# A change to a kernel

A Trainium2 kernel in raw Bass. Each change is traced through the code before it is run; then its result is given, and at the end why.

## The inputs

From the reference program:

~~~python
D_MODEL = 1024
BATCH = 1
SEQ = 256
DEPTH = 2
DEC_BATCH = 8
DEC_SEQ = 4
PAST_LEN = 2048
PAGE_SIZE = 128
POOL_WINDOWS = (2, 4, 8, 16)
N_POOL_GROUPS = len(POOL_WINDOWS)
POOL_GROUP = D_MODEL // 8
POOL_W = N_POOL_GROUPS * POOL_GROUP
POOL_STATE = max(POOL_WINDOWS) - 1
ATT_GROUPS = ((128, 1), (512, 4), (2048, 16))
N_ATT_GROUPS = len(ATT_GROUPS)
HEAD_DIM = 64
HEADS_PER_GROUP = D_MODEL // 128
N_ATT_HEADS = N_ATT_GROUPS * HEADS_PER_GROUP
GROUP_W = HEADS_PER_GROUP * HEAD_DIM
QKV_W = N_ATT_GROUPS * GROUP_W
ATT_OUT_W = GROUP_W
N_BRANCH = 2
IN_COLS = POOL_W + 3 * QKV_W + N_BRANCH * D_MODEL
Q_BLOCK = 128
ALIBI_MAX = 8.0
D_FF = ((8 * D_MODEL // 3 + 255) // 256) * 256
N_EXPERTS = 8
TOP_K = 2
D_FF_EXPERT = 7 * D_MODEL // 2
MOE_BLOCK_ROWS = 512
N_DENSE = (DEPTH + 1) // 2
N_MOE = DEPTH // 2
RMS_EPS = 1e-6
NEG_INF = -1e30
kernel_name = 'hybrid_pool_dilated_attn_decoder_step'
~~~

The reference program's inputs, by name, type and shape:

~~~text
x_prompt: float32 [1, 256, 1024]
x_sample: float32 [8, 4, 1024]
state_pool: float32 [2, 8, 15, 512]
cache_kv_g0: float32 [2, 8, 128, 2, 8, 64]
cache_kv_g1: float32 [2, 8, 512, 2, 8, 64]
cache_kv_g2: float32 [2, 8, 2048, 2, 8, 64]
norm_attn: float32 [2, 1024]
w_in: float32 [2, 1024, 7168]
q_norm: float32 [2, 64]
k_norm: float32 [2, 64]
w_pool: float32 [2, 4, 128, 128]
pool_scale: float32 [2, 512]
w_branch_pool: float32 [2, 512, 1024]
w_branch_attn: float32 [2, 512, 1024]
w_out: float32 [2, 1024, 1024]
norm_ffn: float32 [2, 1024]
w1_dense: float32 [1, 1024, 2816]
w3_dense: float32 [1, 1024, 2816]
w2_dense: float32 [1, 2816, 1024]
router_w: float32 [1, 1024, 8]
router_b: float32 [1, 8]
we_gate: float32 [1, 8, 1024, 3584]
we_up: float32 [1, 8, 1024, 3584]
we_down: float32 [1, 8, 3584, 1024]
~~~

## The kernel

This version passes the check below. Parts that the changes do not touch are left out, as marked.

~~~python
import numpy as np
from contextlib import ExitStack
import concourse.bass as bass
from concourse import mybir
from concourse.alu_op_type import AluOpType as ALU
F32 = mybir.dt.float32
I32 = mybir.dt.int32
U32 = mybir.dt.uint32
F32R = mybir.dt.float32r
ACT = mybir.ActivationFunctionType
AX = mybir.AxisListType
PART = 128
D = 1024
# ... lines 14 to 23 left out
QUAD = 32
POOL_W = 512
PG = POOL_W // PART
IN_COLS = POOL_W + 3 * QKV + 2 * D
# ... lines 28 to 34 left out
NE, FE = 8, 3584
ET = FE // PART
# ... lines 37 to 40 left out
RING = 5
# ... lines 42 to 46 left out
TT = ((0, 128), (128, 128), (256, 32))
SLOTS = 96
SB = SLOTS // QUAD
BLOCKS = 3
EW = (384, 512)
EA = (0, EW[0])
EXTRA = NE * (BLOCKS - 1)
ITEMS = NE + EXTRA
LOW, HIGH = 41216, 11984
SLOPES = np.exp2(-8.0 * np.arange(1, G * H + 1) / (G * H)).astype(np.float32).reshape(G, H)
def shape_constants():
# ... lines 58 to 65 left out
    inv = np.zeros((PART, PG, 16))
    for g, w in enumerate(WINDOWS):
# ... lines 68 to 85 left out
    real = np.stack([np.arange(PART) < n for _, n in TT], axis=1)
# ... lines 87 to 91 left out
def value_steps():
    out, v = [], 0
    for gate, n in enumerate(V_BEHIND):
# ... lines 95 to 99 left out
def chunk_kinds():
    steps = ["W" if kind == "G" else "C" for kind, _ in V_STEPS]
    return ["W"] * N_IN + ["C"] * (N_CACHE // 2) + steps + ["W"] * (KT + N_DENSE)
class Tally:
    def __init__(self, sem, layer, before=0):
        self.sem, self.layer, self.before = sem, layer, before
    def at(self, L, n):
        return self.before + L * self.layer + n
class Banks:
    def __init__(self):
        self.where, self.uses, self.turn = {}, [0] * 8, {}
    def put(self, name, pool=tuple(range(8))):
        n = self.turn.get(pool, 0)
# ... lines 113 to 123 left out
K_STORES = [(g, tt) for g in range(G) for tt in range(3) if (g, tt) != (0, 0)]
def cache_tiles():
    out = [(0, b, 0, b, None) for b in range(BH)]
    for g in (1, 2):
        for t in range(DS):
            out += [(1 + DS * (g - 1) + t, b, g, b, t) for b in range(BH)]
    return out
TILES = cache_tiles()
NT = len(TILES)
NQ = NT // BH
CACHE_SLOTS = 8
def copied_by_act(m):
    left = HB * NT - m
    return left in (8, 7, 6, 5, 4, 2) or left > 11 and m % 2 == 0
FIRST_STEP = 2
def step_tiles(v, part):
# ... lines 140 to 153 stand in the diff
        AFTER.setdefault(_n, []).extend((_kind, _g, tt) for tt in range(3) if (_kind, _g, tt) != ("kt", 0, 0))
MEAN_AT = (14, 18, 22, 26)
SIX, SUMS = (0, 1, 2, 3, 4, 5), (6, 7)
def section_pre():
    return [(("gain", 0), None)] + [(("x", tt, hf), None) for tt in range(3) for hf in range(2)]
def column_job(n):
    return ("z", n) if n < 24 else ("zv", n - 24)
def section_attention():
    js = [(("ssq", 0), None)]
    js += [(("u", c), None) for c in range(PG)]
    for n in range(36):
        if n in (2, 14):
            js.append((("hs", n // 12), SUMS))
        js.append((column_job(n), SIX))
        js += [(job, SIX) for job in AFTER.get(n, [])]
        if n == SCORES_AT:
            js += [(("S", 0, he), SUMS) for he in range(2)]
    for v in range(NU + 1):
        if v + 1 < NU:
            js += [(("S", v + 1, he), UPOOL) for he in range(2)]
        js += [(("kT", 0, m), UKPOOL) for m in step_tiles(v, 0)]
        if v >= 1:
            js.append((("O", v - 1), UPOOL))
        js += [(("kT", 0, m), UKPOOL) for m in step_tiles(v, 1)]
        if v < NU:
            js += [(("T", v, he), UPOOL) for he in range(2)]
    for half in range(HB):
        js.append((("ss", half), ST_BANKS))
        for n in range(0 if half else REST, NT):
            js.append((("kT", half, n), KPOOL))
            if half == 1 and n == PT_AT:
                js += [(("pt", 0), KPOOL), (("pn", 0), KPOOL)]
    js += [(("OS", half), O_BANKS) for half in range(HB)]
    for gate in range(KT):
        for x in range(2):
            js.append(((f"g{gate % 2}", gate // 2 * 2 + x), SIX))
            if (gate, x) == (KT - 1, 0):
                js.append((("ex", 1), KPOOL))
        if gate == 0:
            js += [(("pt", 1), KPOOL), (("pn", 1), KPOOL)]
        elif gate == EX0_GATE:
            js.append((("ex", 0), KPOOL))
    for i in range(KT // 2):
        js += [((name, 2 * i + x), None) for x in range(2) for name in ("pb", "ab")]
    js += [(("wo", c), (c,)) for c in range(KT)]
    return js
def section_dense():
    js = [(("ssq", 1), None)]
    for i in range(FT // 2):
        js += [((name, 2 * i + x), None) for name in ("fa", "fb") for x in range(2)]
    return js + [(("fd", c), None) for c in range(KT)]
def section_moe_prep():
# ... lines 206 to 226 stand in the diff
        b.turn, start = {}, list(b.uses)
        b.where = {}
        for job, pool in section:
            b.put(job, pool or tuple(range(8)))
        out[name] = (dict(b.where), start, [x - y for x, y in zip(b.uses, start)])
    return out
N_GAIN = 2 * KT + PG + 2
N_IN = (IN_COLS - 2 * D) // 256
N_CACHE = 2 * HB * (1 + 2 * BH)
N_MERGE = 3 * KT // 2 + KT // 2
N_ATT = N_IN + N_CACHE + N_MERGE
N_UP, N_DOWN = 2 * (FF // 256), FT // 2
N_DENSE = N_UP + N_DOWN
N_LAYER = N_ATT + N_DENSE
N_EXPERT = 4 * KT + ET // 2
def expert_chunks():
    size = [4 * EW[c // (2 * KT)] if c < 4 * KT else CH for c in range(N_EXPERT)]
    at, out, held = 0, [], []
    for c in list(range(N_EXPERT)) * 2:
        n = size[c] // UNIT
        assert at + n <= UNITS_HELD
        last = max([i for i, (a, k) in enumerate(held) if a < at + n and at < a + k], default=None)
        if len(held) >= N_EXPERT:
            out.append((UNIT * at, size[c], last - N_EXPERT))
# ... lines 251 to 256 left out
C_CACHE, C_MERGE, C_UP, C_DOWN = N_IN, N_IN + N_CACHE, N_ATT, N_ATT + N_UP
# ... lines 258 to 263 left out
C_OF = [c for c, kind in enumerate(KINDS) if kind == "W"]
W_OF = {c: w for w, c in enumerate(C_OF)}
NW_LAYER, NW_ATT = len(C_OF), sum(kind == "W" for kind in KINDS[:N_ATT])
NW = NW_LAYER + NW_ATT
CACHE_ORDER = {c: n for n, c in enumerate(c for c, kind in enumerate(KINDS) if kind == "C")}
CACHE_CHUNK = list(CACHE_ORDER)
W_MERGE, W_BRANCH, W_OUT, W_UP, W_DOWN = N_IN, N_IN + KT, N_IN + 3 * KT // 2, NW_ATT, NW_ATT + N_UP
# ... lines 271 to 274 left out
DMAS = [1] * (N_IN + N_CACHE + KT) + [2] * (KT // 2) + [1] * (KT // 2 + N_DENSE)
# ... lines 276 to 278 left out
def build(nc, io):
# ... lines 280 to 283 left out
    mplans = plan([("prep", section_moe_prep() + section_four(0, UP_BANKS)), ("first", section_moe_item(False, True)),
                   ("steady", section_moe_item(True, True)), ("last", section_moe_item(True, False)),
                   ("extra", section_moe_gather() + section_moe_item(False, False))])
    ctx = ExitStack()
    with ctx:
# ... lines 289 to 293 left out
        def take(n, at=None):
            if at is None:
# ... lines 296 to 322 left out
        pool_at = take(PG * T)
        p_at = take(5 * 768)
        w_pool_at = take(PG * 128)
        w_pool = view(w_pool_at, PG, 128)
# ... lines 327 to 331 left out
        inv_count = view(take(PG * 16), PG, 16)
# ... lines 333 to 343 left out
        router_bias = view(take(NE), NE)
# ... lines 345 to 351 left out
        strips_at = take(PG * UW)
        uflat = view(strips_at, PG, UW)
# ... lines 354 to 367 left out
        poolT = view(pool_at, PG, T)
# ... lines 369 to 374 left out
        pooled = view(p_at + 768 * 3, PG, T)
# ... lines 376 to 378 left out
        u_new = view(p_at + 2112, PG, NS)
# ... lines 380 to 412 left out
        xe_all = view(mtake(NE * KT * SLOTS), NE, KT, SLOTS)
# ... lines 414 to 430 left out
        logits = view(mtake(3 * NE), 3, NE)
# ... lines 432 to 439 left out
        hit1 = view(mtake(3 * NE), 3, NE)
        hit2 = view(mtake(3 * NE), 3, NE)
        gate_a = view(mtake(3 * NE), 3, NE)
        gate_b = view(mtake(3 * NE), 3, NE)
        chosen = view(mtake(3 * NE), 3, NE)
        place_1 = view(mtake(3 * NE), 3, NE)
        slot_of = view(mtake(3 * ITEMS), 3, ITEMS)
        gate_of = view(mtake(3 * ITEMS), 3, ITEMS)
        counts = view(mtake(NE), NE)
# ... lines 449 to 485 left out
        mean_ready = Tally(sem("mean_ready"), 2 * PG)
# ... lines 487 to 516 left out
        y_stored = sem("y_stored")
# ... lines 518 to 522 left out
        combined = sem("all_combined")
# ... lines 524 to 537 left out
            def wait_read(self, e, job):
                b, u = self.where[job]
                e.wait_ge(free[b], self.base(b) + u + 2)
# ... lines 541 to 549 left out
        def item_sec(seq, kind):
            steady, per = mplans["steady"][2], mplans["extra"][2]
            if kind in ("first", "steady"):
                return Sec(mplans[kind][0], (lambda b: moe_start[b] + (seq - 1) * steady[b]) if kind == "steady"
                           else (lambda b: moe_start[b]), mplans[kind][1])
            if kind == "last":
                return Sec(mplans[kind][0], lambda b: moe_start[b] + (NE - 3) * steady[b], mplans[kind][1])
            return Sec(mplans[kind][0], lambda b: moe_start[b] + (NE - 3) * steady[b] - NE * per[b] + seq * per[b],
                       mplans[kind][1])
        def at_item(table, tt, i):
            return table[:, tt, i:i + 1] if isinstance(i, int) else table[:, tt, bass.ds(i, 1)]
        def wait_chunk(e, L, c):
            e.wait_ge(loaded[c % RING], 16 * (L * dmas_until(N_LAYER, c % RING) + dmas_until(c + 1, c % RING)))
        def wait_expert_chunk(e, seq, c):
            e.wait_ge(expert_loaded[c % E_SEMS], 16 * (seq * (N_EXPERT // E_SEMS) + c // E_SEMS + 1))
        def tile_tokens(row, qt):
            return row.rearrange("p (a r) -> p r a", r=2)[:, qt, :]
        def wait_cache_slot(e, L, S, m):
            q = m // BH - CACHE_SLOTS // BH
            if q >= 0:
                half, n = q // NQ, q % NQ
                if n == NQ - 1:
                    S.wait_full(e, ("ss", half))
                else:
                    e.wait_ge(scored.sem, scored.at(L, half * (NQ - 1) + n + 1))
# ... lines 575 to 581 stand in the diff
                with e.Fori(0, EXTRA) as x:
                    flag = e.value_load(flags_i[0:1, 0, bass.ds(x, 1)], min_val=0, max_val=1)
# ... lines 584 to 591 stand in the diff
            for j in range(J):
                h = 2 * j + he
                src = qT.rearrange("p (g j) t -> p g j t", g=G)[p, :, j, at:at + 16]
                e.tensor_copy(q_all.rearrange("p (g j) b t h -> p g j (b t) h", g=G)[p, :, j, :, h], src)\
                    .then_inc(filled.sem, 1)
                one = view(q_one_at, 2 * J * BH * DS * 32)[p, :]
                e.tensor_copy(strided(one, j * BH * DS * 32 + h, (J * BH * DS * 32, 2), (128, BH), (32 + H, DS)),
                              src[:, 1:G].rearrange("p g (b t) -> p g b t", b=BH)).then_inc(filled.sem, 1)
        block = ctx.enter_context(nc.Block())
        @block.sync
        def _(e):
            for tt, (a, n) in enumerate(TT):
                src = io["x_prompt"][0, a:a + n, :] if tt < 2 else io["x_sample"].rearrange("b t d -> (b t) d")
                e.dma_start(x_raw[0:n, tt, :], src).then_inc(small_loaded, 16)
            e.dma_start(view(const_at, const_end - const_at), io["const_a"]).then_inc(small_loaded, 16)
            def send(L, c, parts):
                assert len(parts) == DMAS[c]
                before = L * N_LAYER + c - RING
                if before >= 0:
                    L0, c0 = divmod(before, N_LAYER)
# ... lines 612 to 619 left out
            def send_attention(L):
                for c in range(N_IN):
# ... lines 622 to 641 left out
                for i in range(KT // 2):
                    dst = view(slot(c), 2, 4, 256)
                    send(L, c, [(dst[:, b], columns(io[name][L], 256 * i))
                                for b, name in enumerate(("w_branch_pool", "w_branch_attn"))])
# ... lines 646 to 650 left out
            def send_dense():
                for i in range(FT // 2):
                    for b, name in enumerate(("w1_dense", "w3_dense")):
# ... lines 654 to 666 left out
            e.wait_ge(copied, LAYERS * 16)
            for i in range(K_HOMES):
                e.wait_ge(k_stored[i], LAYERS * 16 * (len(K_STORES) // K_HOMES))
            def send_item(ex, seq):
                down = io["we_down"][0, ex].rearrange("(f p) n -> p f n", p=PART)
                for c in range(N_EXPERT):
                    at, n, last_held = E_CHUNKS[c]
                    if isinstance(seq, int) and seq == 0 and at + n > RING * CH:
                        e.wait_ge(split_used, NW)
                    e.wait_ge(expert_used, seq * N_EXPERT + N_EXPERT + last_held + 1)
                    if c < 4 * KT:
                        g, b, k = c // (2 * KT), c // KT % 2, c % KT
                        dst, src = expert_chunk(c), io[("we_gate", "we_up")[b]][0, ex, 128 * k:128 * (k + 1), 4 * EA[g]:4 * EA[g] + n]
                    else:
                        i = c - 4 * KT
                        dst, src = expert_chunk(c).rearrange("p (f n) -> p f n", f=2), down[:, 2 * i:2 * i + 2, :]
# ... lines 683 to 703 stand in the diff
            done = []
            def signal(r, inc):
                if inc is not None:
                    r.then_inc(inc, 1)
                elif done:
                    r.then_inc(done.pop(0), 1)
            def mm(out, lhsT, rhs, start, stop, inc=None, mixed=False):
                signal(e.matmul(out, lhsT, rhs, start=start, stop=stop, skip_group_check=mixed), inc)
            def mm3(out, lhsT, rhs, start, stop, inc=None):
                for n, (a, b) in enumerate(((0, 0), (0, 1), (1, 0))):
                    mm(out, lhsT[a], rhs[b], start and n == 0, stop and n == 2, inc if n == 2 else None)
            def turn(out, in_, inc=None):
                signal(e.transpose(out, in_, ident[0:in_.shape[0], 0:in_.shape[0]]), inc)
            def ssq(L, S, i):
                S.wait_free(e, ("ssq", i))
                for k in range(KT):
# ... lines 720 to 741 left out
            def project(S, job, w, rhs, n=KT, normed=None, merged=None):
                S.wait_free(e, job)
                for k in range(n):
                    if normed is not None:
                        e.wait_ge(xl_ready.sem, normed + k + 1)
                    if merged is not None:
# ... lines 748 to 751 left out
            for tt, (_, n) in enumerate(TT):
# ... lines 753 to 763 left out
            def attention(L):
# ... lines 765 to 780 left out
                def head_factors(c):
# ... lines 782 to 784 left out
                    for i in range(4):
                        S.wait_free(e, ("bc", c + i))
                    row = c % 12 // 4
                    for i in range(4):
                        p = slice(QUAD * i, QUAD * (i + 1))
                        mm(S.ps(("bc", c + i))[:, 0:T], v_tok[p, 0, 2, 128 * row:128 * (row + 1)],
                           head_rms[p, c // 12, :], True, True, full[S.bank(("bc", c + i))])
# ... lines 792 to 809 left out
                for c in range(PG):
                    column_tile(("u", c), c, xl_ready.at(L, 0) if c == 0 else None)
                for n in range(36):
                    column_tile(column_job(n), PG + n)
                    if 5 <= n < 26 and n % 4 == 1:
                        head_sums(n - 5)
                    for job in AFTER.get(n, []):
                        kind, i = job[0:2]
                        if kind == "bc":
                            if i % 4 == 0:
                                head_factors(i)
                        elif job == ("ut", 0):
                            S.wait_read(e, ("u", PG - 1))
                            turn_rows(job, lambda k: uflat[:, k, 16:16 + SEQ], SEQ - STATE, STATE)
                        elif job == ("ut", 1):
                            turn_rows(job, lambda k: u_new[:, k, :], 0, NS)
                        elif kind == "st":
                            S.wait_free(e, job)
                            e.wait_ge(state_loaded, 16 * (L + 1))
                            for k in range(PG):
                                turn(S.ps(job)[:, 120 * k:120 * (k + 1)], stateraw[0:120, 128 * k:128 * (k + 1)],
                                     full[S.bank(job)] if k == PG - 1 else None)
                        elif kind == "yp":
# ... lines 833 to 836 left out
                        elif kind == "kt":
                            S.wait_read(e, ("bc", 12 + 4 * i + 3))
                            turn_rows(job, lambda k: kT[:, 4 * i + k, :], *TT[job[2]])
                        else:
                            S.wait_read(e, ("zv", 4 * i + 3))
                            turn_rows(job, lambda k: vT[i][:, k, :], *TT[job[2]], strided=i > 0 and job[2] < 2)
                    if n == SCORES_AT:
                        S.wait_read(e, ("bc", 23))
# ... lines 845 to 856 left out
                def values(v):
# ... lines 858 to 862 left out
                    for i, (g, kt) in enumerate(((0, 0), (0, 1), (1, qt), (2, qt))):
# ... lines 864 to 949 left out
                def cache_values(v):
# ... lines 951 to 958 left out
                    for n in range(v % NQ * BH, (v % NQ + 1) * BH):
# ... lines 960 to 962 left out
                        last = n == NT - 1
                        mm(S.ps(job)[32 * b:32 * b + 32], p, tile, False, last, full[S.bank(job)] if last else None, mixed=True)
# ... lines 965 to 972 left out
                for kind, n in V_STEPS:
# ... lines 974 to 979 left out
                    elif n == EX0_GATE:
# ... lines 981 to 990 left out
                for c in range(KT):
# ... lines 992 to 998 left out
                    elif c >= 1:
# ... lines 1000 to 1026 left out
            def turn_tokens(tt, hf):
                job, (a, n) = ("xt", tt, hf), TT[tt]
# ... lines 1029 to 1044 left out
            for tt in range(3):
                job = ("pos", tt)
                P.wait_free(e, job)
                for t2 in range(tt):
                    mm(P.ps(job)[:, 0:NE], ones, chosen[:, t2, :], t2 == 0, False)
                mm(P.ps(job)[:, 0:NE], tri, chosen[:, tt, :], tt == 0, True, full[P.bank(job)])
            P.wait_free(e, ("cnt", 0))
            for tt in range(3):
                mm(P.ps(("cnt", 0))[:, 0:NE], ones, chosen[:, tt, :], tt == 0, tt == 2,
# ... lines 1054 to 1074 left out
            def item(i, seq, kind):
                I = item_sec(seq, kind)
                ahead = kind in ("first", "steady")
                rows = xe_all[:, 0 if kind == "extra" else i]
                if kind == "extra":
                    e.wait_ge(x_hot, 3 * seq + 3)
                    gather(I, 0)
                    gather(I, 1)
                    e.wait_ge(xe_ready, seq + 1)
                def turn_gates(r):
                    job = ("gst", r)
                    I.wait_free(e, job)
                    for tt in range(3):
                        turn(I.ps(job)[:, 128 * tt:128 * (tt + 1)], gated[:, tt, 128 * r:128 * (r + 1)],
                             full[I.bank(job)] if tt == 2 else None)
                def combine(name, tt):
                    for x in range(4):
                        I.wait_free(e, (name, tt, x))
                    for a in range(2):
                        for r in range(SB):
                            for x in range(4):
                                p, job, last = slice(QUAD * x, QUAD * (x + 1)), (name, tt, x), (a, r) == (1, SB - 1)
                                mm(I.ps(job)[:, 0:256], hotT[p, r, tt, :], ye_split[p, a, r, :], (a, r) == (0, 0), last,
                                   full[I.bank(job)] if last else None, mixed=True)
                def turn_hidden(g, r):
                    job, n = ("ht", g, r), EW[g] // 128
                    I.wait_free(e, job)
                    I.wait_read(e, ("eu", g, r))
                    for i in range(n):
                        turn(I.ps(job)[:, 128 * i:128 * (i + 1)], m_h[r][:, 128 * i:128 * (i + 1)],
                             full[I.bank(job)] if i == n - 1 else None)
                def four_columns(g, b, k):
                    c = KT * (2 * g + b) + k
                    wait_expert_chunk(e, seq, c)
# ... lines 1109 to 1117 left out
                def four_outputs(i):
                    c = 4 * KT + i
                    wait_expert_chunk(e, seq, c)
                    w = expert_chunk(c).rearrange("p (f n) -> p f n", f=2)
                    for f in (2 * i, 2 * i + 1):
                        at, x = hidden_place(f)
                        at = 128 * at + QUAD * x
                        for r in range(SB):
                            job, last = ("ed", r // 2), f == ET - 1 and r in (1, 2)
                            for y in range(4):
                                mm(I.ps(job)[QUAD * y:QUAD * (y + 1), 256 * (r % 2):256 * (r % 2 + 1)], hT[:, r, at:at + QUAD],
                                   w[:, f % 2, 256 * y:256 * (y + 1)], (f, r % 2) == (0, 0), f == ET - 1,
                                   full[I.bank(job)] if last and y == 3 else None, mixed=True)
                    done.append(expert_used)
                for k in range(KT):
                    if kind == "first":
                        if k + 2 < KT:
                            gather_four(P, 0, k + 2)
                        P.wait_read(e, ("xa", 0, k))
                    if kind == "steady" and i == 4:
                        item_sec(0, "first").wait_read(e, ("xa", 1, k))
                    four_columns(0, 0, k)
                    if kind == "first":
                        if k == 0:
                            e.wait_ge(m_hot, 6)
                        gather_four(I, 1, k)
                    if k in (1, 3, 5) and kind in ("steady", "last"):
                        if k == 1:
                            for bank in PAIR:
                                I.wait_before(e, bank)
                        combine("cb", k // 2)
                for k in range(KT):
# ... lines 1150 to 1163 stand in the diff
                    I.wait_free(e, ("ed", n))
                for i in range(ET // 2):
                    if i == 6:
# ... lines 1167 to 1175 stand in the diff
                    for tt in range(3):
                        combine("co", tt)
                    assert not done
            through_items(e, item)
            through_extras(e, item)
        @block.scalar
        def _(e):
            def copy(S, job, out, in_):
                S.wait_full(e, job)
                S.freed(e.activation(out, in_, ACT.Copy), job)
            def square(S, name, k):
                S.wait_read(e, (name, k))
                e.activation(work[:, k, :], xT[:, k, :], ACT.Square).then_inc(sq_ready.sem, 1)
            def norm(L, S, i, w, after=None):
                for k in range(KT if i == 0 else 0):
                    if after is not None:
# ... lines 1192 to 1220 left out
            e.dma_start(router[:, :, 0:NE], io["router_w"][0].rearrange("(k p) n -> p k n", p=PART)).then_inc(router_loaded, 16)
            e.dma_start(router_bias, bass.AP(io["router_b"].tensor, io["router_b"].offset, [[0, PART], [1, NE]])).then_inc(router_loaded, 16)
            e.wait_ge(ones_set, 3)
            pre.wait_read(e, ("x", 2, 1))
            def attention(L):
# ... lines 1226 to 1233 left out
                                 accum_out=stats[:, 16 + u:17 + u]).then_inc(exp_ready.sem, 1)
                def scale(u):
                    e.wait_ge(rden_ready.sem, rden_ready.at(L, u + 1))
                    e.activation(probs[u % 4], probs[u % 4], ACT.Copy, scale=stats[:, 32 + u:33 + u]).then_inc(p_first.sem, 1)
                split_high(L, 2)
                for n in range(37):
                    if n % 2 == 0 and n // 2 + 3 < N_IN:
                        split_high(L, n // 2 + 3)
                    c = n - 1
                    if 0 <= c < 24:
                        if c == 20:
                            e.wait_ge(u_stored, 16 * U_STORES * (L + 1))
                        S.wait_full(e, ("z", c))
                        e.activation(head_sq[:, c % KT, :], S.ps(("z", c))[:, 0:T], ACT.Square).then_inc(hsq_ready.sem, 1)
                        S.freed(e.activation(qT[:, c, :] if c < 12 else kT[:, c - 12, :], S.ps(("z", c))[:, 0:T], ACT.Copy),
                                ("z", c))
# ... lines 1250 to 1256 stand in the diff
                        job = ("hs", (c - 13) // 12)
                        S.wait_full(e, job)
                        S.freed(e.activation(head_rms[:, job[1], :], S.ps(job)[:, 0:T], ACT.Sqrt,
                                             bias=eps[:, 0:1], scale=1.0 / HD), job)
                    for job in AFTER.get(c, []):
                        if job[0] == "vt":
                            _, g, tt = job
                            count = TT[tt][1]
                            copy(S, job, v_tok[0:count, tt, g, :], S.ps(job)[0:count])
                def cache_copy(m):
                    if copied_by_act(m):
                        wait_cache_slot(e, L, S, m)
                        copy(S, ("kT", m // NT, m % NT), cacheT[L][m % CACHE_SLOTS], S.ps(("kT", m // NT, m % NT))
                             .rearrange("p (j m) -> p j m", j=J))
                scale(0)
                scale(1)
# ... lines 1273 to 1294 left out
                for n in range(KT):
# ... lines 1296 to 1305 left out
                    elif n == 2:
                        S.wait_read(e, ("yp", PG - 1))
# ... lines 1308 to 1367 left out
            def token_rows(tt, hf):
                n, job = TT[tt][1], ("xt", tt, hf)
                copy(P, job, x_tok[0:n, tt, 512 * hf:512 * (hf + 1)], P.ps(job)[0:n])
            def token_high(tt, hf):
                n, cols = TT[tt][1], slice(512 * hf, 512 * (hf + 1))
# ... lines 1373 to 1395 left out
            def item(i, seq, kind):
                I = item_sec(seq, kind)
                ahead = kind in ("first", "steady")
# ... lines 1399 to 1402 left out
                def hidden_turned(g, r):
                    job = ("ht", g, r)
# ... lines 1405 to 1421 left out
                for r in range(SB):
                    I.wait_read(e, ("gst", r))
# ... lines 1424 to 1426 left out
            through_items(e, item)
            through_extras(e, item)
        @block.vector
        def _(e):
# ... lines 1431 to 1433 left out
            def split_low(L, w):
                c, gw = C_OF[w], L * NW_LAYER + w
                e.wait_ge(hi_ready, gw + 1)
                s = w_split[gw % SRING]
                e.tensor_tensor(s[:, 1, :], view(slot(c), CH), s[:, 0, :].bitcast(F32), ALU.subtract).then_inc(lo_ready, 1)
            def norm(L, S, i, w):
                if i == 0:
                    split_low(L, w)
# ... lines 1442 to 1452 left out
                if i == 1:
                    split_low(L, w)
# ... lines 1455 to 1465 left out
            e.sem_inc(x_hot, 3 * NE)
            e.sem_inc(xe_ready, NE)
            for tt, (a, n) in enumerate(TT):
# ... lines 1469 to 1476 left out
            def attention(L):
                S = att_sec(L)
                at = 0
                for count in (KT, KT, PG, 1, 1):
# ... lines 1481 to 1486 left out
                if L == 0:
                    split_low(0, 0)
                norm(L, S, 0, 1)
                e.wait_ge(ones_set, 3 + L)
                for c in range(PG):
                    if c == 2:
                        split_low(L, 2)
# ... lines 1494 to 1514 left out
                    v, he = u // 2, u % 2
                    j, qt = UNITS[v]
                    job, p = ("S", v, he), probs[u % 4]
                    S.wait_full(e, job)
                    for g in range(G):
                        at, w = BLOCK_AT[g], BLOCK_W[g]
                        table = SEQ * qt if g == 0 else 2 * SEQ + PART * (g - 1)
                        r = e.scalar_tensor_tensor(out=p[:, at:at + w], in0=dist[:, table:table + w],
                                                   scalar=-float(SLOPES[g, 2 * j + he]), in1=S.ps(job)[:, at:at + w],
                                                   op0=ALU.mult, op1=ALU.add)
                    S.freed(r, job)
                    S.wait_read(e, job)
                    e.tensor_reduce(stats[:, u:u + 1], p, AX.X, ALU.max, negate=True).then_inc(max_ready.sem, 1)
                def inverted(u):
                    e.wait_ge(exp_ready.sem, exp_ready.at(L, u + 1))
                    e.reciprocal(stats[:, 32 + u:33 + u], stats[:, 16 + u:17 + u]).then_inc(rden_ready.sem, 1)
                rows = 0
                for n in range(37):
                    c = n - 1
                    pooled_first = ("yp", 0) in AFTER.get(c, [])
                    if n % 2 == 0 and n // 2 + 3 < N_IN and not pooled_first:
                        split_low(L, n // 2 + 3)
                    if c == SCORES_AT + 1:
                        inverted(0)
                        inverted(1)
                    if c in (13, 25):
                        half = (c - 13) // 12
                        S.wait_read(e, ("hs", half))
                        e.reciprocal(head_rms[:, half, :], head_rms[:, half, :]).then_inc(hrstd_ready.sem, 1)
                    for job in AFTER.get(c, []):
                        kind, i = job[0:2]
                        if kind == "bc":
                            S.wait_full(e, job)
                            S.wait_read(e, ("z", i))
                            t, g = (qT[:, i, :], q_gain) if i < 12 else (kT[:, i - 12, :], gain[:, N_GAIN - 1:N_GAIN])
                            S.freed(e.scalar_tensor_tensor(out=t, in0=t, scalar=g, in1=S.ps(job)[:, 0:T],
                                                           op0=ALU.mult, op1=ALU.mult), job)
                        elif job == ("ut", 0):
                            copy(S, job, utok[0][0:STATE, :], S.ps(job)[0:STATE])
                        elif job == ("ut", 1):
                            copy(S, job, utok[1][0:NS, :], S.ps(job)[0:NS])
                        elif kind == "st":
                            S.wait_full(e, job)
                            for g in range(PG):
                                r = e.tensor_copy(u_all[:, g, :, 0:STATE], S.ps(job)[:, 120 * g:120 * (g + 1)]
                                                  .rearrange("p (b s) -> p b s", b=DB))
                            S.freed(r, job)
                        elif kind == "yp":
                            S.wait_full(e, job)
                            S.freed(e.tensor_scalar(poolT[:, i, :], S.ps(job)[:, 0:T], gain[:, 16 + i:17 + i], None, ALU.mult), job)
                        elif kind == "kt":
                            count = TT[job[2]][1]
                            if rows >= K_HOMES:
                                e.wait_ge(k_stored[rows % K_HOMES], 16 * (L * (len(K_STORES) // K_HOMES) + rows // K_HOMES))
                            copy(S, job, k_tok[rows % K_HOMES][0:count], S.ps(job)[0:count])
                            rows += 1
                    if pooled_first:
                        split_low(L, n // 2 + 3)
                    if c in MEAN_AT:
                        mean(MEAN_AT.index(c))
                    if c == SCORES_AT:
                        biased(0)
                        biased(1)
                def cache_copy(m):
                    if not copied_by_act(m):
                        wait_cache_slot(e, L, S, m)
                        copy(S, ("kT", m // NT, m % NT), cacheT[L][m % CACHE_SLOTS], S.ps(("kT", m // NT, m % NT))
                             .rearrange("p (j m) -> p j m", j=J))
                for v in range(NU + 1):
                    for he in range(2):
                        if v + 1 < NU:
                            biased(2 * (v + 1) + he)
                        if he == 1 and v + 1 < NU:
                            inverted(2 * (v + 1))
                        for m in step_tiles(v, he):
                            cache_copy(m)
                    if v + 1 < NU:
                        inverted(2 * (v + 1) + 1)
# ... lines 1593 to 1624 left out
                for m in range(REST, HB * NT):
# ... lines 1626 to 1635 left out
                    if m == HB * NT - 8:
                        split_low(L, W_MERGE)
# ... lines 1638 to 1647 left out
                for n in range(KT):
# ... lines 1649 to 1652 left out
                    split_low(L, W_MERGE + n + 1)
                    if n == 0:
                        new_probs(1)
                    elif n == 3:
                        branch_low(0, poolT)
                    elif n == EX0_GATE + 1:
# ... lines 1659 to 1661 left out
                for i in range(KT // 2):
                    split_low(L, W_BRANCH + i + 1)
# ... lines 1664 to 1676 left out
                for i in range(KT // 2):
                    if W_OUT + i + 1 < NW_ATT + (L == 0):
                        split_low(L, W_OUT + i + 1)
                    add_to_x(S, "wo", (2 * i, 2 * i + 1))
                wait_x(S, "wo")
            def ffn():
                S = dense_sec
                norm(0, S, 1, W_UP + 1)
                for i in range(FT // 2):
                    if i >= 1:
                        split_low(0, W_UP + 2 * i + 1)
                    split_low(0, W_UP + 2 * i + 2)
# ... lines 1689 to 1694 left out
                for w in range(W_DOWN + 1, NW_LAYER):
                    split_low(0, w)
                split_low(1, 0)
# ... lines 1698 to 1711 left out
            def token_low(tt, hf):
                n, cols = TT[tt][1], slice(512 * hf, 512 * (hf + 1))
# ... lines 1714 to 1725 left out
            for tt in range(3):
                step(e.scalar_tensor_tensor(out=logits[:, tt, :], in0=P.ps(("lt", 0))[:, 2 * RPAD * tt:2 * RPAD * tt + NE],
# ... lines 1728 to 1735 left out
            for n, hit in enumerate((hit1, hit2)):
                for tt in range(3):
                    step(e.tensor_scalar(hit[:, tt, :], places[:, 0:NE], best_f[:, tt, n:n + 1], real[:, tt:tt + 1],
# ... lines 1739 to 1745 left out
            def of_block(table, b):
                if b == 0:
                    return table[:, :, 0:NE]
                return table[:, :, NE:].rearrange("p t (e b) -> p t e b", b=BLOCKS - 1)[:, :, :, b - 1]
            def gates_of():
# ... lines 1751 to 1757 left out
                for b in range(BLOCKS):
                    step(e.tensor_tensor(of_block(gate_of, b), gate_a, gate_b, ALU.add), b == BLOCKS - 1)
            for tt in range(3):
                job = ("pos", tt)
                P.wait_full(e, job)
                P.freed(e.scalar_tensor_tensor(out=place_1[:, tt, :], in0=P.ps(job)[:, 0:NE], scalar=1.0,
                                               in1=chosen[:, tt, :], op0=ALU.add, op1=ALU.mult), job)
            copy(P, ("cnt", 0), counts, P.ps(("cnt", 0))[:, 0:NE])
# ... lines 1766 to 1768 left out
            for b in range(BLOCKS):
                step(e.tensor_scalar(of_block(slot_of, b), place_1, -(1.0 + SLOTS * b), None, ALU.add), b == BLOCKS - 1)
            def one_hots(x, item, signal):
                for tt in range(3):
                    e.tensor_scalar(onehot[x // 4][:, tt, SLOTS * (x % 4):SLOTS * (x % 4 + 1)].rearrange("p (r s) -> p r s", r=SB),
                                    slot_row, at_item(slot_of, tt, item), None, ALU.is_equal).then_inc(signal, 1)
# ... lines 1775 to 1789 left out
            for b in range(1, BLOCKS):
                step(e.tensor_scalar(flag_f.rearrange("p (e b) -> p e b", b=BLOCKS - 1)[:, :, b - 1], counts, float(SLOTS * b), None,
                                     ALU.is_gt), b == BLOCKS - 1)
            step(e.tensor_tensor_scan(flag_sum[0:1, :], ones[0:1, 0:EXTRA], flag_f[0:1, :], float(NE), ALU.mult, ALU.add))
# ... lines 1794 to 1796 left out
            def item(i, seq, kind):
                I = item_sec(seq, kind)
                ahead = kind in ("first", "steady")
                at = NE + i if kind == "extra" else i
# ... lines 1801 to 1804 left out
                def take_gates(r):
                    job = ("gst", r)
# ... lines 1807 to 1810 left out
                def ye_low(r):
                    job = ("ed", r // 2)
                    e.wait_ge(eh_ready, SB * seq + max(r + 1, 2))
# ... lines 1814 to 1818 left out
                def add_rows(name, tt):
                    n = TT[tt][1]
# ... lines 1821 to 1830 left out
                if kind == "extra":
# ... lines 1832 to 1841 left out
                    e.memset(stats[:, 0:1], 0.0).then_inc(xe_ready, 1)
                if kind in ("steady", "last"):
                    for tt in range(3):
                        add_rows("cb", tt)
                for k in range(1, KT if kind == "first" else 0, 2):
                    if k + 2 < KT:
                        evict_four(P, 0, k + 2)
                    evict_four(I, 1, k)
                if kind == "first":
                    gates_of()
                gates()
                for r in range(SB):
                    hidden(0, r)
                for r in range(SB):
                    take_gates(r)
                for r in range(SB):
                    I.wait_read(e, ("ht", 0, r))
# ... lines 1859 to 1866 stand in the diff
            through_items(e, item)
            L8 = item_sec(NE - 1, "last")
            for tt in range(3):
                for x in range(4):
                    L8.wait_read(e, ("co", tt, x))
            through_extras(e, item)
            e.memset(stats[:, 0:1], 0.0).then_inc(combined, 1)
        @block.gpsimd
        def _(e):
            e.memset(router, 0.0).then_inc(router_zeroed, 1)
            e.memset(ones, 1.0).then_inc(ones_set, 1)
            e.memset(eps, EPS).then_inc(ones_set, 1)
            e.memset(uflat, 0.0).then_inc(ones_set, 1)
            e.wait_ge(ones_set, 3)
            pre.wait_read(e, ("x", 2, 1))
            def attention(L):
                S = att_sec(L)
# ... lines 1884 to 1893 left out
                S.wait_read(e, ("ut", 0))
                e.dma_start(io["pool_prompt"][L, 0], utok[0][0:STATE, :]).then_inc(u_stored, 16)
                S.wait_read(e, ("ut", 1))
# ... lines 1897 to 1899 left out
                S.wait_read(e, ("st", 0))
                n = 0
                for g in range(PG):
# ... lines 1903 to 1914 left out
                for n in sorted(ROW_TILES):
                    for kind, g, tt in (job for job in AFTER[n] if job[0] in ("kt", "vt")):
# ... lines 1917 to 1920 left out
                        elif (g, tt) != (0, 0):
# ... lines 1922 to 1953 left out
            def store_rows(L, g, tt, kv, rows, signal):
                a, n = TT[tt]
                if kv == 1 and g and tt < 2:
                    dst = io[f"kv{g}_prompt"][L, 0, :, kv].rearrange("(a r) h d -> r a (h d)", r=2)[tt]
                elif tt == 2:
# ... lines 1959 to 1982 left out
def kernel(**inputs):
# ... lines 1984 to 1994 left out
    return tuple(r.results[0]["out_" + name] for name, _ in _OUTS)
~~~

## The check

Each version is built for the chip and then run in the instruction-level simulator with its race detector on. The run must end, and the outputs must be finite and agree with the reference within bounds. A version can fail by a data race, a semaphore race, a deadlock, NaN or inf, wrong values, a read of memory that it has not written, or a refusal by the build. The simulator fills memory that was never written with NaN and refuses most reads of bytes that still belong to an earlier tile.

## Change 1, to the kernel above

~~~diff
--- before.py
+++ after.py
@@ -140,14 +140,15 @@
     at = BH * (v - FIRST_STEP) + 2 * part
     return [m for m in (at, at + 1) if 0 <= m < NT]
 REST = step_tiles(NU, 1)[-1] + 1
-SCORES_AT = 34
+SCORES_AT = 32
 K_HOMES = 4
 MAX_AT, EXP_AT, SCALE_AT, PT_AT = 3, 6, 9, 14
 EX0_GATE = 4
-AFTER = {5: [("ut", 0)], 7: [("ut", 1)], 9: [("st", 0)], 27: [("yp", c) for c in range(PG)]}
+AFTER = {5: [("ut", 0)], 7: [("ut", 1)], 9: [("st", 0)], 33: [("yp", c) for c in range(PG)]}
+KEY_FACTORS_AT = (27, 28, 30)
 for _i in range(3):
     AFTER[16 + 2 * _i] = [("bc", 4 * _i + _x) for _x in range(4)]
-    AFTER.setdefault(28 + 2 * _i, []).extend([("bc", 12 + 4 * _i + _x) for _x in range(4)])
+    AFTER.setdefault(KEY_FACTORS_AT[_i], []).extend([("bc", 12 + 4 * _i + _x) for _x in range(4)])
 ROW_TILES = {31: [("kt", 0), ("vt", 0)], 32: [("vt", 1)], 34: [("kt", 1)], 35: [("kt", 2), ("vt", 2)]}
 for _n, _kinds in ROW_TILES.items():
     for _kind, _g in _kinds:
@@ -206,21 +207,21 @@
     js = [(("rl", 0), (0,))] + [(("xt", tt, hf), (1, 2, 3, 4, 5, 7)) for hf in range(2) for tt in range(3)]
     js += [(("lt", 0), (6,))]
     return js + [(job, (0, 6, 1, 2)) for job in (("pos", 0), ("pos", 1), ("pos", 2), ("cnt", 0))]
-GATE_BANKS, UP_BANKS, PAIR, FOUR, ALL = (0, 1, 2), (3, 4, 5), (6, 7), (6, 7, 4, 5), tuple(range(8))
-def rows_of(name, pool):
-    return [((name, tt, x), pool) for tt in range(3) for x in range(4)]
+GATE_BANKS, UP_BANKS, PAIR, FOUR = (0, 1, 2), (3, 4, 5), (6, 7), (6, 7, 4, 5)
+def rows_of(name):
+    return [((name, tt, x), FOUR) for tt in range(3) for x in range(4)]
 def section_moe_gather():
     return [(("xe", n), UP_BANKS) for n in range(2)]
 def section_four(q, pool=None):
     return [(("xa", q, k), pool) for k in range(KT)]
 def section_moe_item(before, ahead):
     js = [(("eg", 0, r), GATE_BANKS) for r in range(SB)]
-    js += rows_of("cb", FOUR) if before else section_four(1, PAIR) if ahead else []
+    js += rows_of("cb") if before else section_four(1, PAIR) if ahead else []
     js += [(("eu", 0, r), UP_BANKS) for r in range(SB)] + [(("eg", 1, r), GATE_BANKS) for r in range(SB)]
-    js += [(("ht", 0, r), UP_BANKS) for r in range(SB)] + [(("gst", r), UP_BANKS) for r in range(SB)]
+    js += [(("ht", 0, r), PAIR) for r in range(SB)] + [(("gst", r), PAIR) for r in range(SB)]
     js += [(("eu", 1, r), UP_BANKS) for r in range(SB)] + [(("ht", 1, r), GATE_BANKS) for r in range(SB)]
     js += [(("ed", n), PAIR) for n in range(2)]
-    return js if ahead else js + rows_of("co", ALL)
+    return js if ahead else js + rows_of("co")
 def plan(sections):
     b, out = Banks(), {}
     for name, section in sections:
@@ -575,7 +576,7 @@
         def through_items(e, item):
             for i in range(NE):
                 item(i, i, "first" if i == 0 else "steady" if i < NE - 1 else "last")
-        def through_extras(e, item, at_end=None):
+        def through_extras(e, item):
             e.wait_ge(flags_ready, 1)
             items = e.value_load(flags_i[0:1, 2, EXTRA - 1:EXTRA], min_val=NE, max_val=ITEMS)
             with e.If(items > NE):
@@ -584,8 +585,6 @@
                     seq = e.value_load(flags_i[0:1, 1, bass.ds(x, 1)], min_val=NE, max_val=ITEMS - 1)
                     with e.If(flag > 0):
                         item(x, seq, "extra")
-                if at_end is not None:
-                    at_end()
         def place_queries(e, half, he):
             at = SEQ + 16 * half
             p = slice(64 * he, 64 * he + 64)
@@ -683,21 +682,11 @@
                     e.dma_start(dst, src).then_inc(expert_loaded[c % E_SEMS], 16)
             for i in range(NE):
                 send_item(i, i)
-            def store_y(tt):
-                a, n = TT[tt]
+            through_extras(e, lambda x, seq, kind: send_item(x // (BLOCKS - 1), seq))
+            e.wait_ge(combined, 1)
+            for tt, (a, n) in enumerate(TT):
                 dst = io["y_prompt"][0, a:a + n, :] if tt < 2 else io["y_sample"].rearrange("b t d -> (b t) d")
                 e.dma_start(dst, x_tok[0:n, tt, :]).then_inc(y_stored, 16)
-            L8 = item_sec(NE - 1, "last")
-            for tt in range(3):
-                for x in range(4):
-                    L8.wait_read(e, ("co", tt, x))
-                store_y(tt)
-            def store_again():
-                e.wait_ge(combined, 1)
-                for tt in range(3):
-                    store_y(tt)
-                e.wait_ge(y_stored, 96)
-            through_extras(e, lambda x, seq, kind: send_item(x // (BLOCKS - 1), seq), store_again)
             e.wait_ge(y_stored, 48)
         @block.tensor
         def _(e):
@@ -1150,14 +1139,12 @@
                     four_columns(0, 1, k)
                 for k in range(KT):
                     four_columns(1, 0, k)
-                    if k == 2:
-                        for r in range(SB):
-                            turn_hidden(0, r)
-                    elif k == 4:
-                        for r in range(SB):
-                            turn_gates(r)
-                    elif k == 3:
+                    if k < SB:
+                        turn_hidden(0, k)
+                    elif k < 2 * SB:
+                        if k == SB:
                             e.wait_ge(m_hot, 6 + 3 * seq + 3)
+                        turn_gates(k - SB)
                 for k in range(KT):
                     four_columns(1, 1, k)
                 for n in range(2):
@@ -1167,9 +1154,8 @@
                         for r in range(SB):
                             I.wait_read(e, ("ht", 1, r))
                     four_outputs(i)
-                    if i == 2:
-                        for r in range(SB):
-                            turn_hidden(1, r)
+                    if 1 <= i < 1 + SB:
+                        turn_hidden(1, i - 1)
                 if not ahead:
                     I.wait_read(e, ("ed", 0))
                     I.wait_read(e, ("ed", 1))
@@ -1250,7 +1236,7 @@
                     elif c >= 24:
                         v = c - 24
                         copy(S, ("zv", v), vT[v // 4][:, v % 4, :], S.ps(("zv", v))[:, 0:T])
-                        if c == 35:
+                        if c == SCORES_AT + 1:
                             soften(0)
                             soften(1)
                     if c in (13, 25):
@@ -1859,8 +1845,6 @@
                     hidden(1, r)
                 for r in range(SB):
                     ye_low(r)
-                if kind == "extra":
-                    e.wait_ge(y_stored, 48)
                 if not ahead:
                     for tt in range(3):
                         add_rows("co", tt)
~~~

### Trace

1. The diff, in order.
 - `SCORES_AT` goes 34→32. The `yp` jobs move from after column 27 to after column 33. The key-side `bc` jobs go from columns 28/30/32 to 27/28/30. This touches banks SIX and SUMS, probs, pooled, poolT, and the split-weight chain.
 - `rows_of` loses its pool argument: `co` takes FOUR (6,7,4,5) in place of ALL. `ht 0` and `gst` move from UP_BANKS to PAIR.
 - `through_extras` loses `at_end`.
 - Sync engine: y is stored once, after `combined`. `y_stored` ends at 48.
 - Tensor engine: `turn_hidden(0,r)`, `turn_gates(r)` and `turn_hidden(1,r)` are spread one per step.
 - Scalar engine: `soften` moves from c == 35 to SCORES_AT + 1 = 33.
 - Vector engine: the wait on `y_stored` 48 in extras is gone.

2. Key factors. After column 27 the Tensor engine runs `head_factors(12)`. Its `head_rms[:,1,:]` needs `head_sums` for c = 20..23, issued at n = 25. The Scalar Sqrt and the Vector reciprocal for half 1 both sit at c = 25. Can they be stuck behind column 27? Neither needs anything later than column 25, so they complete. SIX rotation: columns 22..27 hold six banks, and bc 12..15 take the banks of columns 22..25, which Scalar reads at c = 22..25. Column 28 then takes column 26's bank, bc16 takes 27's, and bc17..19 take those of bc12..14, which Vector frees at c = 27. This closes without a cycle.

3. The expansion matrix `v_tok[p, 0, 2, ...]` is read by bc jobs up to column 30. It is overwritten by `vt` of group 2 at tile 0, after column 35. The order remains on the safe side. `kt` 0 at 31 needs bc 15 (column 27), and `kt` 1 at 34 needs bc 19 (column 28). `vt` 1 at 32 needs zv 7, which is column 31. All of these are produced earlier.

4. Scores after column 32: the Tensor engine waits read of `("bc", 23)`, which Vector frees at c = 30. Vector runs `biased(0)` and `biased(1)` at c = 32. At c = 33 it runs `inverted(0)`, which waits for Scalar's `soften(0)`, also at c = 33 after the copy of zv 9 (column 33). The Tensor engine issues column 33 without needing `inverted`. This closes.

5. Do the probs overlap pooled? `pooled` starts at p_at + 2304. With probs taken as 512 words each (line left out), probs 0 and 1 end at p_at + 1024. `biased(2)` and `biased(3)` come in the unit loop, after Vector has waited full of each `yp` in its own program order. The last mean is at c = 26, before `biased(0)` at c = 32. No overlap in time appears.

6. The split chain around `yp` on Vector:
 `pooled_first = ("yp", 0) in AFTER.get(c, [])`
 `if n % 2 == 0 and n // 2 + 3 < N_IN and not pooled_first: split_low(L, n // 2 + 3)`
 and after the jobs
 `if pooled_first: split_low(L, n // 2 + 3)`.
 The second form has no bound. Before the change, c = 27 and n = 28 gave w = 17. Now c = 33 and n = 34 give w = 17 + 3 = 20.
 N_IN = (IN_COLS − 2·1024)/256. IN_COLS = 512 + 3·1536 + 2048 = 7168, so N_IN = 5120/256 = 20. As a cross-check, 4 u columns plus 36 others make 40 columns of 128, two per chunk, hence 20 chunks. So w = 20 is outside the input weights; it equals W_MERGE.

7. Does anything supply `split_low(0, 20)`? It does `e.wait_ge(hi_ready, gw + 1)`, that is 21. Scalar's loop runs `split_high(L, n // 2 + 3)` only under `n // 2 + 3 < N_IN`, so its last is w = 19 at n = 32. With w = 0..19 split, the count is 20, one short.

8. Can Scalar reach `split_high(0, 20)` while Vector stands still? The place of that call is left out, so test by the data. `KINDS` begins with 20 "W", then N_CACHE // 2 "C". N_CACHE = 2·HB·(1 + 2·BH); with HB = 2 and BH = 4 (8 decode batches in two halves) that is 36, so 18 "C". Then follow the V_STEPS kinds, and the first "G" gives the next "W". Therefore C_OF[20] ≥ 38. `send` works over `RING` = 5 slots and takes the `before = L * N_LAYER + c - RING` path, so chunk 38 needs chunk 33 (a cache chunk) consumed. The exact wait is in lines left out, but the slot is the one of chunk 33.

9. Consuming the cache chunks means transposes `kT`, evicted by `cache_copy`. `copied_by_act(m)` is false for early odd m, where `left > 11` and m is odd. Those copies are Vector's, in `for v in range(NU + 1)`, after the n loop. The Tensor engine's next units also need Vector: `S(v+1)` is read only by `biased`, and scaled probabilities for later units need `inverted`. Vector is held inside n = 34 and issues none of these. So the kT banks fill, cache chunks stop being released, chunk C_OF[20] is never sent, its high half cannot be made from loaded data, and `hi_ready` stays at 20.

10. Could the wait be met by another increment? `hi_ready` is waited by `gw + 1` per weight, and all 20 earlier weights are already counted. The later `split_low(L, W_MERGE)` at `m == HB * NT - 8` confirms that weight 20 belongs far into the cache phase. If the wait somehow passed, `lo_ready` would gain one extra count per layer. The cycle comes first, in layer 0.

11. MoE banks: `ht 0` takes 6,7,6, `gst` takes 7,6,7, and `ed` takes 6,7. ht(0,2) needs ht(0,0) read and gst(0) needs ht(0,1) read. The readers are partly left out; the printed parts show no cycle. `co` over FOUR reuses each bank once per token tile, read by `add_rows` tile by tile.

12. Stores: Sync now waits `combined` 1 before all three stores and waits 48 at the end. The removed Vector wait guarded x_tok against the early stores, which no longer exist. The two removals match each other.

13. Weighing: moving `yp` to column 33 makes Vector perform an unbounded `split_low(0, 20)`, which waits for a high half whose chunk sits behind cache work that Vector itself must do. This holds on every schedule and comes in the first layer, ahead of any MoE code. The forecast is a deadlock.

Verdict before the run: it deadlocks (chance of passing: 4 in 100).

### Result

The version deadlocked.

~~~text
DeadlockException: Deadlock detected!
simulate(): machine quiescent with 28 timeline(s) still parked — deadlock:
  core 0 I-115: parked on SemWait { wait: SyncWait { sync_type: semaphore, id: 153, ant_name: Some("cache_chunk_used"), wait_mode: sem_ge_imm, wait_value: Some(1), wait_reg: None }, receive_overhead_ns: 0 }
  core 0 I-18718: parked on SemWait { wait: SyncWait { sync_type: semaphore, id: 103, ant_name: Some("psum_full3"), wait_mode: sem_ge_imm, wait_value: Some(16), wait_reg: None }, receive_overhead_ns: 8 }
  core 0 I-20492: parked on SemWait { wait: SyncWait { sync_type: semaphore, id: 154, ant_name: Some("chunk_high_ready"), wait_mode: sem_ge_imm, wait_value: Some(21), wait_reg: None }, receive_overhead_ns: 7 }
[cut]
~~~

## Trying a fix

Steps 6 to 9 found this fault: `chunk_high_ready` waiting for 21 is `hi_ready` at `gw + 1` with w = 20. A repair can give the postponed call its missing `N_IN` bound; bounding it keeps `yp` at column 33. The cut message hides other waiters.

~~~diff
--- before.py
+++ after.py
@@ -1555,5 +1555,5 @@
                             copy(S, job, k_tok[rows % K_HOMES][0:count], S.ps(job)[0:count])
                             rows += 1
-                    if pooled_first:
+                    if pooled_first and n // 2 + 3 < N_IN:
                         split_low(L, n // 2 + 3)
                     if c in MEAN_AT:
~~~

At n = 34 the call is now skipped, so Vector goes on to the cache copies and weight 20 is split once, at `W_MERGE`. Weight 17 is already split at n = 28 by the first form. The deadlock may have hidden a fault in the moved scores, the expert banks or the single store of y, but the printed waits there close, so passing is likely. Chance of passing: 88 in 100.

The patched version passed the check.

The run confirms that bounding the postponed call ends the deadlock with the rest of the change in place; the patched version was not run on a chip. The patch cures the fault and gives up no part of the change. With `yp` at 33 the guarded call now never runs, since n = 34 fails the bound. The cause leans on step 9, whose "So the kT banks fill" is false: the first cache tiles come at v = 2.

## Why change 1 failed

The deciding rule comes from the code: a wait needs an increment that does not depend on work that the waiter has yet to do. Before the change only the place of `yp` protected the unbounded call: after column 27 its index stayed below `N_IN`. A chip would hang too (not run), since the Trainium skill's page on debugging hangs lists unsatisfiable semaphore waits as a cause.

The trace in hindsight. Steps 6 and 7 decided it, and both hold.

Step 9 is false in "So the kT banks fill": `cache_chunk_used` was still below 1, and the first cache tiles come only at v = 2 (`FIRST_STEP`). The Tensor engine stops earlier, likely in the `kt` row tiles: in SIX, `("kt", 2, 2)` reuses the bank of `("kt", 1, 0)`, which Vector, held at c = 33, never reads. Step 8 is not contradicted by this: chunk 38 still comes behind chunk 33, but the wait for 1 shows that the sending of chunks is parked before that, likely at the reuse of the first cache chunk's slot.

Step 8 leaned on left-out lines for Scalar's call and the sender's wait, step 5 on an unseen probs layout, step 11 on unseen readers. The patched version keeps the other edits and passed, which settles steps 2 to 5, 11 and 12 only for the simulator and the paths that this run took.

To carry over. When a job that triggers a loop-indexed call moves to another iteration, recompute the index there and check that the producer on the other engine supplies that index without first needing work that the waiting engine has yet to do.
